# A change to a kernel

A Trainium2 kernel in Tile. Each change is traced through the code before it is run; then its result is given, and at the end why.

## The inputs

From the reference program:

~~~python
D_MODEL = 1024
BATCH = 1
SEQ = 512
DEPTH = 2
CHUNK = 64
N_META = 16
N_HEADS_A = 8
HEAD_DIM = 64
D_A = N_HEADS_A * HEAD_DIM
N_IDX_HEADS = 8
IDX_DIM = HEAD_DIM
TOPK_MAX = 256
POOL_WINDOWS = (2, 4, 8, 16)
N_POOL_GROUPS = len(POOL_WINDOWS)
D_B = D_MODEL // 2
POOL_GROUP_DIM = D_B // N_POOL_GROUPS
Q_BLOCK = 128
ROPE_THETA = 10000.0
EPS = 1e-6
NEG_INF = -1e30
IN_WIDTHS = (D_A, HEAD_DIM, HEAD_DIM, D_A, D_B, D_B, N_IDX_HEADS * IDX_DIM, IDX_DIM, N_IDX_HEADS, 2 * D_MODEL)
D_IN = sum(IN_WIDTHS)
kernel_name = 'hybrid_dsa_pool_gated_block'
_drawn_inputs = setup_inputs
def setup_inputs(seed: int = 0) -> dict:
    key = jax.random.key(seed)
    ks = jax.random.split(key, 12)
    def nrm(k, shape, scale):
        return scale * jax.random.normal(k, shape, jnp.float32)
    return {
        'x': nrm(ks[0], (BATCH, SEQ, D_MODEL), 1.0),
        'meta_tokens': nrm(ks[1], (N_META, D_MODEL), 1.0),
        'norm_gain': 1.0 + nrm(ks[2], (DEPTH, D_MODEL), 0.05),
        'w_in': nrm(ks[3], (DEPTH, D_MODEL, D_IN), D_MODEL ** -0.5),
        'q_norm_gain': 1.0 + nrm(ks[4], (DEPTH, HEAD_DIM), 0.05),
        'k_norm_gain': 1.0 + nrm(ks[5], (DEPTH, HEAD_DIM), 0.05),
        'pool_w': nrm(ks[6], (DEPTH, N_POOL_GROUPS, POOL_GROUP_DIM, POOL_GROUP_DIM), POOL_GROUP_DIM ** -0.5),
        'pool_b': nrm(ks[7], (DEPTH, D_B), 0.02),
        'pool_scale': 1.0 + nrm(ks[8], (DEPTH, D_B), 0.1),
        'w_branch_a': nrm(ks[9], (DEPTH, D_A, D_MODEL), D_A ** -0.5),
        'w_branch_b': nrm(ks[10], (DEPTH, D_B, D_MODEL), D_B ** -0.5),
        'w_out': nrm(ks[11], (DEPTH, D_MODEL, D_MODEL), D_MODEL ** -0.5),
    }
def setup_inputs(seed=0):
    import zlib
    import numpy as np
    out = dict(_drawn_inputs(seed))
    spreads = {}
    factors = {'q_norm_gain': 8.0, 'k_norm_gain': 8.0, 'pool_b': 6.016}
    for name, (base, spread) in spreads.items():
        noise = np.random.default_rng([zlib.crc32(name.encode()), seed]).standard_normal(out[name].shape)
        drawn = base * np.exp(spread * noise) if base else spread * noise
        out[name] = jnp.asarray(drawn.astype(out[name].dtype))
    for name, factor in factors.items():
        out[name] = (out[name] * factor).astype(out[name].dtype)
    return out
~~~

## The kernel

This version passes the check below. Parts that the changes do not touch are left out, as marked.

~~~python
from collections import deque
from contextlib import ExitStack, nullcontext
import concourse.bass as bass
import concourse.tile as tile
from concourse import mybir
from concourse._compat import with_exitstack
F32 = mybir.dt.float32
F32R = mybir.dt.float32r
AF = mybir.ActivationFunctionType
OP = mybir.AluOpType
AX = mybir.AxisListType
D = 1024
KT = D // 128
T = 528
NM = 16
NH = 8
HD = 64
EPS = 1e-6
BIG = 1e30
TAKEN = -3e38
IDX_SCALE = (NH ** -0.5) * (HD ** -0.5)
TOK = [(0, 16), (16, 128), (144, 128), (272, 128), (400, 128)]
HB = 272
NCOL = 968
LB = 6
PB = 4
R_ATT = (1.95, 1.7)
FULL = 1.0
CAP = 1.5
W0 = 16
LAG0 = 2
LAG1 = 2
LAG2 = 3
LAG3 = 3
FI = 6
QN = 2
R_IDX = 3
UF = 2
QI = 3
LEAD = 5
NK = [144, 272, 400, 528]
KPARTS = [[(0, 144)], [(0, 272)], [(0, 400)], [(0, 272), (272, 256)]]
KV = 200
class Metered:
    def __init__(self, engine, cost):
        self.engine, self.cost, self.us = engine, cost, 0.0
    def __getattr__(self, name):
        fn = getattr(self.engine, name)
        def call(*a, **k):
            self.us += self.cost(name, *a)
            return fn(*a, **k)
        return call
def cols(ap):
    n = 1
    for d in ap.shape[1:]:
        n *= d
    return n
def pe_cost(name, out, a, b):
    if name == "transpose":
        return 0.082 if a.dtype == F32R else 0.107
    n = cols(b)
    if a.dtype == F32R:
        return max(n / 2167, 0.107)
    return 4 * n / 2400 / (2 if out.shape[0] <= 64 else 1)
def dve_cost(name, out, a=None, *rest):
    if name == "memset":
        return 0.1
    n = max(cols(out), cols(a))
    return 0.15 + n * (0.00052 if name in ("tensor_copy", "tensor_scalar") else 0.00104)
@with_exitstack
def tile_block(ctx: ExitStack, tc: tile.TileContext, x, meta, w_in, pool_w, w_a, w_b, w_out, rows, hgain, c_tab, out):
    nc = tc.nc
    act, gp = nc.scalar, nc.gpsimd
    pe, dve = Metered(nc.tensor, pe_cost), Metered(nc.vector, dve_cost)
    one = ctx.enter_context(tc.tile_pool(name="one", bufs=1))
    wpool = ctx.enter_context(tc.tile_pool(name="wpool", bufs=2))
    tmp = ctx.enter_context(tc.tile_pool(name="tmp", bufs=2))
    psum = ctx.enter_context(tc.tile_pool(name="psum", bufs=4, space=bass.MemoryType.PSUM))
    ctx.enter_context(tc.manual_schedule(engines={mybir.EngineType.PE, mybir.EngineType.DVE}))
    def f(ap):
        return ap.bitcast(F32)
    BANKS = {"d": 3, "a": 4, "v": 1}
    def bank(tag, dt=F32):
        return psum.tile([128, 512], dt, tag=tag, name=tag, bufs=BANKS[tag])
    def w_rows(w, c0, cols):
        return w.rearrange("(k p) e -> p k e", p=128)[:, :, c0:c0 + cols]
    chunks = []
    mixed, by_dma, plain, keep = set(), set(), set(), set()
# ... lines 89 to 104 left out
    W = {"load": 0, "prep": 0, "use": 0}
    raws, ready = {}, {}
    def w_place():
# ... lines 108 to 110 left out
        raws[c] = [wpool.tile([128, kt // 2, 2048 // kt], F32, tag="raw", name="raw", bufs=4) for s in range(2)]
        return c
    def w_fetch(c, s):
        kt = chunks[c][0][0].shape[1]
        for src, o in chunks[c]:
            nc.sync.dma_start(raws[c][s][:, :, o:o + src.shape[2]], src[:, s * kt // 2:(s + 1) * kt // 2, :])
# ... lines 117 to 130 left out
    def w_prep_enqueue(casts_first=False, after=None):
# ... lines 132 to 149 left out
        def high(s):
            his[s] = split(0)
            act.copy(his[s], raws[c][s])
        def low(s):
            dve.tensor_sub(split(1), raws[c][s], f(his[s]))
            if s == 1 and c not in keep:
                del raws[c]
# ... lines 157 to 160 left out
        def minus(s):
            t = split(1)
            act.activation(t, raws[c][s], AF.Copy, scale=-1.0)
            gp.dma_start(t, raws[c][s], accum_op=OP.add)
        def plus(s):
            t = split(0)
            act.copy(t, raws[c][s])
            if s == 1:
                del raws[c]
# ... lines 170 to 176 left out
        elif c in by_dma:
            prep_q.extend((lambda: minus(0), lambda: minus(1), lambda: plus(0)))
            if c in metas:
                prep_q.append(lambda: meta_queries(metas[c], raws[c]))
# ... lines 181 to 183 left out
    def mixed_prep(c):
        r0, r1 = raws[c]
# ... lines 186 to 223 left out
        def i8():
            lo("a22")
            del raws[c]
# ... lines 227 to 237 left out
    def chunk(ahead=True):
# ... lines 239 to 241 left out
        if ahead:
            w_prep_enqueue()
        return ready.pop(c)
# ... lines 245 to 248 left out
    def later(fn, n=2):
        pend.append((count[0] + n, fn))
# ... lines 251 to 266 left out
    def group_done():
        count[0] += 1
        due = [p for p in pend if p[0] <= count[0]]
        for p in due:
            pend.remove(p)
        for p in due:
            p[1]()
        if prep_q and hold[0]:
            hold[0] -= 1
            prep_one()
        half_done()
        spare[0] += FULL * (pe.us - seen[0]) - (dve.us - seen[1])
        spare[0] = min(spare[0], CAP)
        seen[0], seen[1] = pe.us, dve.us
        while spare[0] > 0 and sel:
            before = dve.us
            try:
                next(sel[0])
            except StopIteration:
                sel.popleft()
            spare[0] -= dve.us - before
        seen[1] = dve.us
# ... lines 289 to 345 left out
    RES = [one.tile([128, KT, T], F32, tag="R", name="res")]
# ... lines 347 to 355 left out
    BV = one.tile([128, 4, 2, 64], F32, name="BV")
# ... lines 357 to 382 left out
    hhi = one.tile([128, KT, T], F32R, name="hhi")
    hlo = one.tile([128, KT, T], F32R, name="hlo")
# ... lines 385 to 387 left out
    def norm_half(l, hf, rstd, lag=1, pool=(1, 3, 5, 7)):
        a, n = (0, HB) if hf == 0 else (HB, T - HB)
        rb = bank("a")
        for t in ((0, 1, 2) if hf == 0 else (3, 4)):
            s, m = TOK[t]
            pe.transpose(rb[:, s - a:s - a + m], rstd[:m, t:t + 1].to_broadcast([m, 128]), ident[:m, :m])
        if hf == 0:
            NF[0] = [one.tile([128, 4, T], F32, tag=tag, name="nf") for tag in ("Ahi", "Alo")]
        nf = [NF[0][k // 4][:, k % 4, a:a + n] for k in range(KT)]
        for k in range(KT + lag):
            if k < KT:
                t = nf[k]
                dve.scalar_tensor_tensor(t, RES[0][:, k, a:a + n], parT[:, l * 8 + k:l * 8 + k + 1], rb[:, :n],
                                         op0=OP.mult, op1=OP.mult)
                end = act.copy(hhi[:, k, a:a + n], t)
            if k >= lag:
                j = k - lag
                (gp if j in pool else dve).tensor_sub(hlo[:, j, a:a + n], nf[j], f(hhi[:, j, a:a + n]))
        return end.ins
    def by_columns(ps, n, passes):
        for p, (h, w) in enumerate(passes):
            for k in range(KT):
                j = slice(32 * (k % 4), 32 * (k % 4) + 32)
                pe.matmul(ps[j, :n], h(k), w(k), start=p == 0 and k < 4, stop=p == len(passes) - 1 and k >= 4,
                          skip_group_check=True)
    def meta_sum(ps, n, then):
# ... lines 414 to 419 left out
        later(add, 1)
    def meta_queries(g, raw):
        ps = bank("d")
        by_columns(ps, 256, [(lambda k: NM[k // 4][:, k % 4, :], lambda k: raw[k // 4][:, k % 4, :])])
        dst = qm[:, 4 * g:4 * g + 4, :]
        later(lambda: meta_sum(ps, 256, lambda total: q_post(0, total, True, dst, g)), 1)
    def tok_group(t, w):
# ... lines 427 to 429 left out
        for h in H:
            for k in range(KT):
# ... lines 432 to 434 left out
        for k in range(KT):
            pe.matmul(ps[:m, :e], hhi[:, k, s:s + m], w[1][k][:, :e], start=False, stop=k == KT - 1)
        return ps
    def plain_mm(ps, t, k, raw):
        s, m = TOK[t]
        pe.matmul(ps[:m, :KV], NF[0][k // 4][:, k % 4, s:s + m], raw[k // 4][:, k % 4, :KV], start=k == 0,
                  stop=k == KT - 1)
    def plain_trio(raw, mid):
        pss = [bank("v"), bank("d"), bank("d")]
        for k in range(KT):
            for t in (1, 2):
                plain_mm(pss[t], t, k, raw)
        mid()
        by_columns(pss[0], KV, [(lambda k: NF[0][k // 4][:, k % 4, 0:32], lambda k: raw[k // 4][:, k % 4, :KV])])
        return pss
    def plain_group(t, raw):
        ps = bank("d")
        for k in range(KT):
            plain_mm(ps, t, k, raw)
# ... lines 454 to 456 left out
    def dense(w, mt_, a, n, rhs=H, kt=KT, late=False):
        ps = bank("d")
        c = slice(mt_ * 128, (mt_ + 1) * 128)
# ... lines 460 to 463 left out
        for e, (ww, r, k) in enumerate(steps):
            pe.matmul(ps[:, :n], ww[k][:, c], r[:, k, a:a + n], start=e == 0, stop=e == len(steps) - 1)
            if (e + 1) % (len(steps) // parts) == 0 and e + 1 < len(steps):
                (group_done if (e + 1) * 4 // len(steps) == 2 and parts == 4 else half_done)()
# ... lines 468 to 470 left out
    def kv_post(l, t, ps):
# ... lines 472 to 481 left out
        for g, (C, S) in enumerate(((Cg, Sg), (ctab, stab))):
# ... lines 483 to 486 left out
        if t:
            act.activation(V[:, t - 1, :], ps[:, 64:128], AF.Copy, scale=0.5)
            if t == 1:
                act.copy(X0["w"], ps[:, 192:200])
                later(late_weights, 1)
# ... lines 492 to 494 left out
        else:
            act.activation(VM, ps[:m, 64:128], AF.Copy, scale=0.5)
            def meta_values():
                rp = bank("a")
                pe.matmul(rp[:, :64], repl, VM, start=True, stop=True)
                for h in range(NH):
                    dve.tensor_scalar(BV[:, h // 2, h % 2, :], rp[:, :64], hmask[:, h:h + 1], None, op0=OP.mult)
            later(meta_values, 3)
# ... lines 503 to 518 left out
        later(second, 1)
        later(third, 2)
        later(trans, 4)
    def q_post(t, ps, normed, dst, g=0):
# ... lines 523 to 527 left out
        C, S = (Cg[:m, t], Sg[:m, t]) if normed else (ctab[:m, t], stab[:m, t])
# ... lines 529 to 542 left out
        if normed:
            qs = tmp.tile([128, 544], F32R, tag="L", name="qs", bufs=LB)[:, :512].rearrange("p (h c) -> p h c", h=4)
        else:
            qs = tmp.tile([128, 4, 128], F32R, tag="P", name="qs", bufs=PB)
        def second():
            if normed and t == 0:
                dve.tensor_tensor(v1, v1, rq[:m, :, None].to_broadcast([m, 4, 64]), op=OP.mult)
            act.copy(qs[:m, :, 0:64], v1)
            if normed and t:
                norms()
        def third():
            dve.tensor_sub(qs[:m, :, 64:128], v1, f(qs[:m, :, 0:64]))
        def trans():
            tp = bank("a", F32R)
            for h in range(4):
                pe.transpose(tp[:, h * 128:h * 128 + m], qs[:m, h, :], identr[:m, :m])
            act.copy(dst, f(tp).rearrange("p (h c) -> p h c", h=4)[:, :, :m])
        later(second, 1)
        later(third, QN if normed else QI)
        later(trans, QN + 1 if normed else QI + 1)
    SC = {}
    def index_steps(i, g, qS):
        n = NK[i]
        for hh in range(4):
            h = 4 * g + hh
            r = tmp.tile([128, 544], F32, tag="L", name="r", bufs=LB)
            for o, w in KPARTS[i]:
                ps = bank("a")
                pe.matmul(ps[:, :w], qS[:, hh, :], KI[0][:, 0, o:o + w], start=True, stop=False)
                pe.matmul(ps[:, :w], qS[:, hh, :], KI[0][:, 1, o:o + w], start=False, stop=True)
                e = min(w, n - o)
                act.activation(r[:, o:o + e], ps[:, :e], AF.Relu, scale=wab[:, i - 1, h:h + 1])
            later(lambda h=h, r=r: accumulate(i, h, r), 1)
            yield
    def accumulate(i, h, r):
        n = NK[i]
        if h == 0:
            SC[i] = tmp.tile([128, n], F32, tag=f"sc{i}", name=f"sc{i}", bufs=1)
            dve.tensor_scalar(SC[i], r[:, :n], wsg[:, i - 1, 0:1], 0.0, op0=OP.mult, op1=OP.add)
        else:
            dve.scalar_tensor_tensor(SC[i], r[:, :n], wsg[:, i - 1, h:h + 1], SC[i], op0=OP.mult, op1=OP.add)
        if h == NH - 1:
            dve.memset(SC[i][0:64, n - 64:n], -BIG)
            if i % 2:
                sel.append(topk_steps([i - 1, i]))
    X0 = {name: one.tile([128, n], F32, name=f"late_{name}") for name, n in (("w", NH), ("abs", 4), ("sign", 4))}
    def late_weights():
        wp = bank("a")
        w4 = X0["w"].rearrange("p (g a b) -> p a g b", g=2, a=2)
        for a in range(2):
            pe.matmul(wp[64 * a:64 * a + 64, :4].rearrange("p (g b) -> p g b", g=2), ident[:, 64:128], w4[:, a],
                      start=True, stop=True)
        act.activation(X0["abs"], wp[:, :4], AF.Abs, scale=IDX_SCALE)
        act.activation(X0["sign"], wp[:, :4], AF.Sign, scale=-1.0)
    def late_queries(g, raw):
        ps = bank("d")
        for k in range(KT):
            for a in range(2):
                pe.matmul(ps[64 * a:64 * a + 64, :128], NF[0][k // 4][:, k % 4, 80:144],
                          raw[k // 4][:, k % 4, 128 * a:128 * a + 128], start=k == 0, stop=k == KT - 1,
                          skip_group_check=True)
        def post():
            p3 = ps[:, :128].rearrange("p (h d) -> p h d", h=2)
            t1 = tmp.tile([128, HB], F32, tag="tt", name="t1", bufs=6)
            t2 = tmp.tile([128, HB], F32, tag="tt", name="t2", bufs=6)
            v1 = t1[:, :128].rearrange("p (h d) -> p h d", h=2)
            dve.tensor_tensor(v1, p3, ctab0[:, None, :].to_broadcast([128, 2, 64]), op=OP.mult)
            dve.tensor_tensor(t2[:, :128].rearrange("p (h a d) -> p h a d", h=2, a=2), swapped(ps[:, :128], 2),
                              stab0.rearrange("p (a d) -> p a d", a=2)[:, None, :, :].to_broadcast([128, 2, 2, 32]),
                              op=OP.mult)
            gp.tensor_tensor(t1[:, :128], t1[:, :128], t2[:, :128], op=OP.add)
            qs = tmp.tile([128, 2, 128], F32R, tag="P", name="qs", bufs=PB)
            dst = tmp.tile([128, 2, 128], F32R, tag="B", name="q0", bufs=8)
            def trans():
                tp = bank("a", F32R)
                for b in range(2):
                    pe.transpose(tp[:, b * 128:b * 128 + 128], qs[:, b, :], identr)
                act.copy(dst, f(tp)[:, :256].rearrange("p (h c) -> p h c", h=2))
            later(lambda: act.copy(qs[:, :, 0:64], v1), 1)
            later(lambda: dve.tensor_sub(qs[:, :, 64:128], v1, f(qs[:, :, 0:64])), QI)
            later(trans, QI + 1)
            later(lambda: fill.append(late_scores(g, dst)), FI - 1)
        later(post, 1)
    def late_scores(g, q):
        n = NK[0]
        for b in range(2):
            r = tmp.tile([128, 544], F32, tag="L", name="r", bufs=LB)
            ps = bank("a")
            pe.matmul(ps[:, :n], q[:, b, :], KI[0][:, 0, :n], start=True, stop=False)
            pe.matmul(ps[:, :n], q[:, b, :], KI[0][:, 1, :n], start=False, stop=True)
            e = 2 * g + b
            act.activation(r[:, n - 1::-1], ps[:, :n], AF.Relu, scale=X0["abs"][:, e:e + 1])
            later(lambda e=e, r=r: late_sum(e, r), 1)
            yield
    def late_sum(e, r):
        n = NK[0]
        if e == 0:
            SC[0] = tmp.tile([128, n], F32, tag="sc0", name="sc0", bufs=1)
            dve.tensor_scalar(SC[0], r[:, :n], X0["sign"][:, 0:1], 0.0, op0=OP.mult, op1=OP.add)
        else:
            dve.scalar_tensor_tensor(SC[0], r[:, :n], X0["sign"][:, e:e + 1], SC[0], op0=OP.mult, op1=OP.add)
        if e == 3:
            later(late_fold, 1)
    def late_fold():
        n = NK[0]
        ps = bank("a")
        for a in range(2):
            pe.matmul(ps[64:128, :n], ident[:, 64 * a:64 * a + 64], SC[0], start=a == 0, stop=a == 1)
        dve.memset(SC[0][0:64, 0:64], BIG)
        dve.memset(SC[0][0:64, 64:n], 0.0)
        dve.tensor_copy(SC[0][64:128, :], ps[64:128, :n])
    def topk_steps(tiles):
        for rnd in range(16):
            now = [i for i in tiles if i or rnd < 2]
            m8 = {}
            for i in now:
                m8[i] = small(8, "m8")
                dve.max(m8[i], SC[i])
            yield
            for i in now:
                dve.match_replace(SC[i], m8[i], SC[i], TAKEN)
            yield
        for i in tiles:
            dve.tensor_scalar(SC[i], SC[i], TAKEN, BIG, op0=OP.not_equal if i else OP.is_equal, op1=OP.mult)
            if i == 0:
                dve.memset(SC[0][0:64, 0:64], BIG)
        yield
    QS = {}
    SIL = {}
    split_q = []
    def attention(ensure):
        st, pvs, pms, turned = {}, {}, {}, []
        def logits(u):
            i, j = divmod(u, 4)
            if j == 0:
                ensure(i)
                pms[i] = tmp.tile([128, NH, 16], F32, tag="pm", name="pm")
# ... lines 680 to 696 left out
                    L[hh] = tmp.tile([128, 544], F32, tag="L", name="lt", bufs=LB)
                e = min(w, n - o)
                dve.tensor_tensor_reduce(L[hh][:, o:o + e], ps[:, :e], SC[i][:, n - 1::-1] if i == 0 else SC[i][:, o:o + e], 1.0,
                                         3e38 if pi == 0 else mn[:, hh:hh + 1], op0=OP.add, op1=OP.min,
                                         accum_out=mn[:, hh:hh + 1])
            dve.tensor_tensor(mn, mn, RQ[:, i, 2 * j:2 * j + 2], op=OP.mult)
            for hh in range(2):
                h = 2 * j + hh
                act.activation(L[hh][:, :n], L[hh][:, :n], AF.Exp, scale=NR[:, i, h:h + 1], bias=mn[:, hh:hh + 1],
                               accum_out=sm[:, hh:hh + 1])
            st[u] = L, sm
        def scale(u):
            i, j = divmod(u, 4)
            n = NK[i]
            L, sm = st[u]
            rs = small(2, "rs")
            dve.reciprocal(rs, sm)
            for hh in range(2):
                act.activation(L[hh][:, 16:n], L[hh][:, 16:n], AF.Copy, scale=rs[:, hh:hh + 1])
                (gp if j < 3 else dve).tensor_scalar(pms[i][:, 2 * j + hh, :], L[hh][:, 0:16], rs[:, hh:hh + 1], None, op0=OP.mult)
            st[u] = L
        def turn(u):
            i = u // 4
            L = st[u]
            pts = []
            for b0 in range(1, i + 2, 2):
                bs = [b for b in (b0, b0 + 1) if b <= i + 1]
                tp = bank("a")
                for x_, b in enumerate(bs):
                    for p in range(2):
                        c = (2 * x_ + p) * 128
                        pe.transpose(tp[:, c:c + 128], L[p][:, TOK[b][0]:TOK[b][0] + 128], ident)
                pt = tmp.tile([128, 4, 128], F32, tag="P", name="pt", bufs=PB)
                act.copy(pt[:, :2 * len(bs)], tp[:, :256 * len(bs)].rearrange("p (a c) -> p a c", c=128))
                pts.append((bs, pt))
            st[u] = pts
        def values(u):
            i, j = divmod(u, 4)
            if j == 0:
                pvs[i] = bank("v")
            for bs, pt in st.pop(u):
                for x_, b in enumerate(bs):
                    for p in range(2):
                        pe.matmul(pvs[i][64 * p:64 * p + 64, j * 128:(j + 1) * 128], V[:, b - 1, :],
                                  pt[:, 2 * x_ + p, :], start=j == 0 and b == 1, stop=False, skip_group_check=True)
        def meta_turn(i):
            tp = bank("a")
            pe.transpose(tp[:, :128], pms[i].rearrange("p h c -> p (h c)"), ident)
            pt = tmp.tile([128, 128], F32, tag="ptm", name="ptm", bufs=1)
            act.copy(pt, tp[:, :128])
            pms[i] = pt
        def meta_values(i):
            for j in range(4):
                pe.matmul(pvs[i][:, j * 128:(j + 1) * 128], BV[:, j].rearrange("p a d -> p (a d)"), pms[i],
                          start=False, stop=True, skip_group_check=True)
        def gated(i):
            s = TOK[i + 1][0]
            dst = SIL["a"][:, :, s:s + 128]
            dve.tensor_tensor(dst, pvs[i].rearrange("p (a c) -> p a c", a=4), dst, op=OP.mult)
            split_q.append((s, 128))
        for u in range(-1, 17):
            if u + 1 < 16:
                logits(u + 1)
            if 0 <= u < 16:
                scale(u)
            yield
            if u + 1 < 16:
                soft(u + 1)
            if u >= 1:
                turned.append(u - 1)
                if u % 4 == 0 or (u > 8 and u % 2 == 0):
                    while turned:
                        values(turned.pop(0))
                if u % 4 == 0:
                    meta_values(u // 4 - 1)
            yield
            if u >= 1 and u % 4 == 0:
                gated(u // 4 - 1)
            if 0 <= u < 16:
                turn(u)
                if u % 4 == 3:
                    meta_turn(u // 4)
            yield
    def meta_attn(qm):
        ps = bank("a")
        q = qm.rearrange("p h c -> p (h c)")
        pe.matmul(ps[:, :16], q, KK[:, 0, 0:16], start=True, stop=False)
        pe.matmul(ps[:, :16], q, KK[:, 1, 0:16], start=False, stop=True)
        yield
        mn, sm = small(1, "mmn"), small(1, "msm")
        lt = tmp.tile([128, 544], F32, tag="L", name="lt", bufs=LB)
        dve.tensor_reduce(mn, ps[:, :16], axis=AX.X, op=OP.min)
        act.activation(lt[:, :16], ps[:, :16], AF.Exp, scale=-1.0, bias=mn, accum_out=sm)
        yield
        rs = small(1, "mrs")
        dve.reciprocal(rs, sm)
        dve.tensor_scalar(lt[:, :16], lt[:, :16], rs, None, op0=OP.mult)
        yield
        tp = bank("a")
        pe.transpose(tp[:16, :128], lt[:, :16], ident)
        pt = tmp.tile([128, 4, 2, 16], F32, tag="P", name="pt", bufs=PB)
        act.copy(pt[:16], tp[:16, :128].rearrange("p (a b c) -> p a b c", a=4, b=2))
        yield
        pv = bank("v")
        for p in range(2):
            pe.matmul(pv[64 * p:64 * p + 64, :64], VM, pt[:16, :, p, :], start=True, stop=True)
        yield
# ... lines 804 to 807 left out
    def sums_of_h(l, s0, n2):
        ts_ = one.tile([128, 2, 2, 4, T // 2], F32R, tag="R", name="hsum")
        c0, c1 = slice(s0, s0 + n2), slice(s0 + n2, s0 + 2 * n2)
# ... lines 811 to 813 left out
        def sums(g):
            k = slice(2 * g, 2 * g + 2)
# ... lines 816 to 822 left out
        def lows(g):
            k = slice(2 * g, 2 * g + 2)
# ... lines 825 to 830 left out
        def fetch(w, g):
            if (w, g) == (0, 1):
                back[w, g] = [(slice(k, k + 1), sheet(n2, "hsheet")[:, None, :n2]) for k in (2, 3)]
            else:
                t = tmp.tile([128, T], F32, tag="B", name="hsheet", bufs=8) if w == 0 else sheet(T, "hsheet")
                back[w, g] = [(slice(2 * g, 2 * g + 2), t[:, :2 * n2].rearrange("p (k c) -> p k c", k=2))]
# ... lines 837 to 843 left out
        def low(w, g):
            for k, t in back.pop((w, g)):
# ... lines 846 to 855 left out
        operands = {
            "a11": lambda s, k: H[s][:, k, c0],
            "a12": lambda s, k: H[s][:, 4 + k, c0],
            "s4": lambda s, k: H[s][:, 4 + k, c1],
            "s1": lambda s, k: t1_[0][:, s, k, :n2],
            "s2": lambda s, k: ts_[:, 0, s, k, :n2],
# ... lines 862 to 867 left out
    def mix_gates(zb, ta, s0, n2, operands, splits, alos):
        base = popped[0] - progress[W["use"]]
        for q in range(8):
# ... lines 871 to 873 left out
            w_prep_enqueue()
# ... lines 875 to 885 left out
            def end():
                done[0] += 1
                group_done()
                while prep_q and (popped[0] < base + 9 * q + LEAD + done[0] * 9 // 7 or (q == 7 and done[0] > 4)):
                    prep_one()
            def gate(eh, t, src, in_sheet):
                j = 2 * q + eh
                cs = slice(s0 + t * n2, s0 + (t + 1) * n2)
                if q < 4:
# ... lines 895 to 897 left out
                    later(lambda: dve.scalar_tensor_tensor(d, th, 1.0, d, op0=OP.add, op1=OP.mult), 2)
                else:
                    act.activation(ta[j - KT][:, cs], src, AF.Tanh, scale=0.5)
# ... lines 901 to 908 left out
            if q >= 4:
                for j in (2 * q - KT, 2 * q + 1 - KT):
# ... lines 911 to 935 left out
            ready.pop(c)
    ss0 = one.tile([128, 5], F32, name="ss0")
    rstd = one.tile([128, 5], F32, name="rstd0")
    dve.memset(ss0, 1.0)
    def x_half(hf, after=None):
# ... lines 941 to 952 left out
        for c in (slice(0, 2), slice(2, 3)) if hf == 0 else (slice(3, 5),):
            with tc.issue_after(raised) if raised else nullcontext():
                raised = inv_rms(rstd[:, c], ss0[:, c])
        for t in (1, 0, 2) if hf == 0 else ts_:
            s, m = TOK[t]
            src = mt if t == 0 else xt[:, t - 1, :]
            kk = KT if t == 0 else 4
            for k0 in range(0, KT, kk):
                tp = bank("v" if t == 0 else "a")
                for k in range(kk):
                    c = (k0 + k) * 128
                    pe.transpose(tp[:, k * m:(k + 1) * m], src[:, c:c + 128], ident[:m, :m])
                with tc.issue_after(squared):
                    (act.copy if (t, k0) in ((1, 4), (2, 0), (3, 4), (4, 4)) else dve.tensor_copy)(
                        RES[0][:, k0:k0 + kk, s:s + m], tp[:, :kk * m].rearrange("p (k c) -> p k c", k=kk))
    x_half(0)
    tp = bank("d")
    pe.transpose(tp[:, :32], par, ident[:32, :32])
    dve.tensor_copy(parT, tp[:, :32])
    halved = norm_half(0, 0, rstd, KT, ())
    for b in range(2):
        NM.append(tmp.tile([128, 4, 32], F32, tag="pm", name="nm"))
        act.copy(NM[b], NF[0][b][:, :, 0:32])
    dve.tensor_scalar(psc, parT[:, 24:32], 0.5, None, op0=OP.mult)
    dve.tensor_reduce(fold, ident.rearrange("p (j c) -> p c j", j=4), axis=AX.X, op=OP.add)
    tables(0, True)
    hooks = {0: lambda: None}
    for l in range(2):
        full = [(0, 0, HB, 0), (1, HB, T - HB, 0)]
        halves = full if l == 0 else [(1, 16, T - 16, 0)]
        KI[0] = one.tile([128, 2, T], F32R, tag="C", name="KI")
        kept = dram.tile([128, KT, T] if l == 0 else [T - 16, D], F32, name=f"kept{l}")
        room = one.tile([128, 4, 512], F32, tag="D", name="turned") if l else None
        def turn_rows(k):
            t = room[:, k % 4]
            dve.transpose(t, RES[0][:, k, 16:])
            rows_ = kept.rearrange("(b i) f -> i b f", i=32)
            def leave():
                for a in range(4):
                    dma(rows_[:, :, k * 128 + 32 * a:k * 128 + 32 * a + 32],
                        t[32 * a:32 * a + 32].rearrange("p (b j) -> p b j", j=32))
            later(leave, 1)
        rate[0] = R_IDX
        def index_queries(t, g, w):
            qi = tmp.tile([128, 4, 128], F32R, tag="B", name="qi", bufs=8)
            ps = tok_group(t, w)
            later(lambda: q_post(t, ps, False, qi), 1)
            later(lambda: fill.append(index_steps(t - 1, g, qi)), FI)
        kv = W["use"] + 1
        pss = plain_trio(raws[kv], hooks[0])
        if l == 0:
            w_prep_enqueue(True)
        early_raw = W["use"]
        w = chunk()
        W["use"] += 1
        if l == 0:
            x_half(1, halved)
        for t in (1, 2):
            later(lambda t=t, ps=pss[t]: kv_post(l, t, ps), 1)
        later(lambda ps=pss[0]: meta_sum(ps, KV, lambda total: kv_post(l, 0, total)), 1)
        group_done()
        if l:
            hooks[1]()
        turns = deque(range(KT))
        def late_chunk(g, c):
            late_queries(g, raws.pop(c))
            w_load()
        for what, t in (("q", 1), ("q", 2), ("k", 3), ("k", 4), ("q", 3), ("q", 4)):
            if what == "k":
                ps = plain_group(t, raws[kv])
                later(lambda t=t, ps=ps: kv_post(l, t, ps), 1)
            elif t == 1:
                late_chunk(0, early_raw)
                if l == 0:
                    halved = norm_half(0, 1, rstd, LAG1)
            else:
                index_queries(t, 0, w)
            if l and turns:
                turn_rows(turns.popleft())
            group_done()
            if (what, t) == ("k", 4):
                del raws[kv]
                w_load()
                w_prep_enqueue(True, None if l else halved)
        w = chunk()
        for t in range(1, 5):
            if t == 1:
                late_chunk(1, early_raw + 2)
            else:
                index_queries(t, 1, w)
            for k in (2 * t - 2, 2 * t - 1) if l == 0 else ():
                dma(kept[:, k, :], RES[0][:, k, :])
            if l and turns:
                turn_rows(turns.popleft())
            group_done()
        s0, n2 = (0, T // 2) if l == 0 else (16, (T - 16) // 2)
        early, late, last_sum, operands = sums_of_h(l, s0, n2)
        def queries(g):
            w = chunk()
            for t in range(1, 5):
                dst = QS[t - 1, g] = tmp.tile([128, 4, 128], F32R, tag="B", name="qq", bufs=8)
                ps = tok_group(t, w)
                later(lambda t=t, ps=ps, dst=dst: q_post(t, ps, True, dst, g), 1)
                group_done()
        tables(l, False)
        sb = one.tile([128, 4, T], F32, tag="D", name="silb")
        for c in range(2):
            w = chunk()
            for mi in range(2):
                j = 2 * c + mi
                for hf, a, n, o in halves:
                    ps = dense(w, mi, a, n)
                    th = sheet(n, "th")
                    act.activation(th[:, :n], ps[:, :n], AF.Tanh, scale=0.5)
                    later(lambda th=th, ps=ps, j=j, a=a, n=n: dve.scalar_tensor_tensor(
                        sb[:, j, a:a + n], th[:, :n], 1.0, ps[:, :n], op0=OP.add, op1=OP.mult), 1)
                    group_done()
                    if hf and early:
                        early.popleft()()
        pw = tmp.tile([128, 4, 128], F32, tag="B", name="pw", bufs=8)
        nc.sync.dma_start(pw, pool_w[l].rearrange("g c d -> c g d"))
        mhi = one.tile([128, 4, T], F32R, tag="Ahi", name="mhi")
        mlo = one.tile([128, 4, T], F32R, tag="Alo", name="mlo")
        def finish(j, u, cur):
            dve.scalar_tensor_tensor(cur[:, 16:544], cur[:, 16:544], 1.0 / (2 << j), u[:, 16:544], op0=OP.mult,
                                     op1=OP.subtract)
        def mix(j, u, pj, l=l, pw=pw, sb=sb, mhi=mhi, mlo=mlo, halves=halves):
            b = parT[:, 16 + 4 * l + j:17 + 4 * l + j]
            s = psc[:, 4 * l + j:4 * l + j + 1]
            pss = []
            for hf, a, n, o in halves:
                ps = bank("a")
                pe.matmul(ps[:, :n], pw[:, j, :], pj[:, 16 + a:16 + a + n], start=True, stop=True)
                pss.append(ps)
            def second():
                for (hf, a, n, o), ps in zip(halves, pss):
                    d = sb[:, j, a:a + n]
                    dve.scalar_tensor_tensor(d, ps[:, :n], b, d, op0=OP.add, op1=OP.mult)
# ... lines 1091 to 1095 left out
            later(second, 1)
            later(third, 2)
        drain()
        for c in (1, 0):
            w = chunk()
            for mi in (1, 0):
# ... lines 1102 to 1104 left out
                for hf, a, n, o in full:
                    ps = dense(w, mi, a, n)
                    act.copy(u[:, 16 + a:16 + a + n], ps[:, :n])
                    group_done()
# ... lines 1109 to 1117 left out
                later(lambda j=j, u=u, cur=cur: finish(j, u, cur), UF + j // 2)
                later(lambda j=j, u=u, cur=cur: mix(j, u, cur), UF + 1 + j // 2)
        zb = one.tile([128, KT, T], F32, tag="C", name="zb")
# ... lines 1121 to 1124 left out
        for c in range(2):
            w = chunk()
            for mi in range(2):
                j = 2 * c + mi
                for hf, a, n, o in halves:
# ... lines 1130 to 1132 left out
                    later(lambda th=th, ps=ps, j=j, a=a, n=n: dve.scalar_tensor_tensor(
                        sa[:, j, a:a + n], th[:, :n], 1.0, ps[:, :n], op0=OP.add, op1=OP.mult), 1)
                    group_done()
# ... lines 1136 to 1151 left out
        for c in range(2):
# ... lines 1153 to 1155 left out
            for mi in range(4):
                j = 4 * c + mi
                for hf, a, n, o in halves:
# ... lines 1159 to 1162 left out
                    group_done() if hf else half_done()
# ... lines 1164 to 1168 left out
        def splits():
            while split_q:
                a, n = split_q.pop(0)
                act.copy(ahi[:, :, a:a + n], sa[:, :, a:a + n])
                alo_q.append((a, n))
        def alos(keep=0):
            while len(alo_q) > keep:
                a, n = alo_q.pop(0)
# ... lines 1177 to 1182 left out
        for c in range(2):
            w = chunk()
            for mi in range(4):
                j = 4 * c + mi
                for hf, a, n, o in (halves if l == 0 else [(0, 16, HB - 16, 0), (1, HB, T - HB, 0)]):
# ... lines 1188 to 1192 left out
                    if j < KT - 1:
# ... lines 1194 to 1196 left out
                    if hf:
                        group_done()
                if c == 0:
                    if mi == 0:
                        RES[0] = one.tile([128, KT, T] if l == 0 else [128, 4, D], F32, tag="R", name="res")
                    if l == 0:
                        for k in (2 * mi, 2 * mi + 1):
                            dma(RES[0][:, k, :], kept[:, k, :])
                    else:
                        dma(RES[0][:, mi, :], kept[128 * mi:128 * mi + 128, :])
        if l == 0:
            with tc.issue_after(pool_end.ins):
                tables(1, True)
            sq = tmp.tile([128, 544], F32, tag="L", name="sqs", bufs=LB)
            mm = one.tile([128, 5], F32, name="msq")
            dve.memset(mm, 1.0)
            def out_group(w, mi, j, halves):
                for hf, a, n, o in halves:
                    ps = dense(w, mi, a, n, late="k" if j == hf == 0 else False)
                    d = RES[0][:, j, a:a + n]
                    dve.scalar_tensor_tensor(d, ps[:, :n], 0.5, d, op0=OP.mult, op1=OP.add)
                    if j == 0:
                        act.activation(sq[:, a:a + n], d, AF.Square, scale=D ** -0.5)
                    elif j < KT - 1:
                        t = tmp.tile([128, HB], F32, tag="tt", name="tq", bufs=6)
                        act.activation(t[:, :n], d, AF.Square, scale=D ** -0.5)
                        gp.tensor_tensor(sq[:, a:a + n], sq[:, a:a + n], t[:, :n], op=OP.add)
                    else:
                        t = last[hf] = tmp.tile([128, HB], F32, tag="tt", name="tl", bufs=6)
                        act.activation(t[:, :n], d, AF.Square, scale=D ** -0.5)
                    group_done()
            last = {}
            def stats(hf):
                sp = bank("a")
                for t in ((0, 1, 2) if hf == 0 else (3, 4)):
                    s, m = TOK[t]
                    o = s - hf * HB
                    pe.matmul(sp[:m, t:t + 1], sq[:, s:s + m], ones, start=True, stop=False)
                    pe.matmul(sp[:m, t:t + 1], last[hf][:, o:o + m], ones, start=False, stop=True)
                c = slice(0, 3) if hf == 0 else slice(3, 5)
                for m, cc in ((16, slice(0, 1)), (128, slice(1, 3))) if hf == 0 else ((128, c),):
                    dve.tensor_scalar(mm[:m, cc], sp[:m, cc], EPS, None, op0=OP.add)
                inv_rms(mm[:, c], None)
            for c in range(2):
                w = chunk()
                for mi in range(2):
                    out_group(w, mi, 2 * c + mi, halves)
            w2 = chunk()
            flush_prep()
            w3 = chunk(ahead=False)
            for hs in (halves[:1], halves[1:]):
                for c, w in ((2, w2), (3, w3)):
                    for mi in range(2):
                        out_group(w, mi, 2 * c + mi, hs)
                    if c == 2 and hs[0][0] == 1:
                        w_prep_enqueue()
                if hs[0][0] == 0:
                    later(lambda: stats(0), 1)
                    later(lambda: norm_half(1, 0, mm, LAG2), 2)
            hooks = {0: lambda: stats(1), 1: lambda: norm_half(1, 1, mm, LAG3)}
        else:
            for c in range(4):
                w = chunk()
                for t in range(1, 5):
                    s, m = TOK[t]
                    rt = RES[0][:, t - 1, c * 256:(c + 1) * 256]
                    ps = bank("d")
                    steps = [(jj, k) for k in range(KT) for jj in range(3)]
                    if c == 0 and t == 1:
                        steps.sort(key=lambda e: e[1] == KT - 1)
                    for e, (jj, k) in enumerate(steps):
                        h, ww = ((hhi, w[0]), (hhi, w[1]), (hlo, w[0]))[jj]
                        pe.matmul(ps[:, :256], h[:, k, s:s + m], ww[k], start=e == 0, stop=e == len(steps) - 1)
                    ot = tmp.tile([128, HB], F32, tag="tt", name="ot", bufs=6)
                    dve.scalar_tensor_tensor(ot[:, :256], ps[:, :256], 0.5, rt, op0=OP.mult, op1=OP.add)
                    nc.sync.dma_start(out[0, s - 16:s + 112, c * 256:(c + 1) * 256], ot[:, :256])
                    group_done()
_INS = ['x', 'meta_tokens', 'w_in', 'pool_w', 'w_branch_a', 'w_branch_b', 'w_out']
_OUT = (1, 512, 1024)
_INV_FREQ = [
    0x3f800000, 0x3f3ff911, 0x3f0ff59a, 0x3ed7e89b, 0x3ea1e89b, 0x3e72d423, 0x3e361887, 0x3e088d77,
    0x3dcccccd, 0x3d99940d, 0x3d6655c2, 0x3d2cba15, 0x3d0186e3, 0x3cc2434f, 0x3c91ad39, 0x3c5a7bf2,
    0x3c23d70a, 0x3bf5b9b0, 0x3bb8449c, 0x3b8a2e77, 0x3b4f3e38, 0x3b1b690d, 0x3ae91528, 0x3aaec98e,
    0x3a83126f, 0x3a44948c, 0x3a136a16, 0x39dd1725, 0x39a5cb60, 0x3978a815, 0x393a7753, 0x390bd472]
def _tables():
    import numpy as np
    inv = np.array(_INV_FREQ, np.uint32).view(np.float32)
    ang = (np.arange(T, dtype=np.float32)[:, None] * inv[None, :]).astype(np.float64)
    cos, sin = np.cos(ang), np.sin(ang)
    c = np.concatenate([cos, cos], axis=1)
    s = np.concatenate([-sin, sin], axis=1)
    tab = np.zeros((128, NCOL), np.float32)
    tab[:, :128] = np.eye(128)
    for g in range(4):
        w = 2 << g
        tab[:, 128 + 16 * g:144 + 16 * g] = w / np.minimum(np.arange(1, 17), w)
    tab[:16, 192:320] = np.tile(np.eye(16), (1, 8))
    tab[:, 320:328] = np.repeat(np.eye(8), 16, axis=0)
    for t, (a, n) in enumerate(TOK):
        tab[:n, 328 + 64 * t:392 + 64 * t] = c[a:a + n]
        tab[:n, 648 + 64 * t:712 + 64 * t] = s[a:a + n]
    return tab
def kernel(**inputs):
    import numpy as np
    import concourse.bacc as bacc
    from concourse.bass_utils import run_bass_kernel_spmd
    nc = bacc.Bacc("TRN2", target_bir_lowering=False, num_devices=1)
    arrays, args = {}, []
    given = [(name, np.ascontiguousarray(inputs[name])) for name in _INS]
    rows = [np.asarray(inputs[n]).reshape(-1, 128) for n in ('norm_gain', 'pool_b', 'pool_scale')]
    heads = [np.asarray(inputs[n]).reshape(-1) for n in ('q_norm_gain', 'k_norm_gain')]
    given += [("rows", np.concatenate(rows)), ("head_gains", np.concatenate(heads)), ("tables", _tables())]
    for name, a in given:
        arrays[f"in_{name}_dram"] = a
# ... lines 1311 to 1316 left out
~~~

## The check

Each version is built for the chip and then run in the instruction-level simulator with its race detector on. The run must end, and the outputs must be finite and agree with the reference within bounds. A version can fail by a data race, a semaphore race, a deadlock, NaN or inf, wrong values, a read of memory that it has not written, or a refusal by the build. The simulator fills memory that was never written with NaN and refuses most reads of bytes that still belong to an earlier tile. Tile gives a tile its slot at its first write; tiles of one tag take their slots in the order in which the code first writes them, while other ready work may be reordered; a deadlock over slots is found when the kernel is built.

## Change 1, to the kernel above

~~~diff
--- before.py
+++ after.py
@@ -747,7 +747,8 @@
             pms[i] = pt
         def meta_values(i):
             for j in range(4):
-                pe.matmul(pvs[i][:, j * 128:(j + 1) * 128], BV[:, j].rearrange("p a d -> p (a d)"), pms[i],
+                r = slice(32 * j, 32 * j + 32)
+                pe.matmul(pvs[i][:, j * 128:(j + 1) * 128], BV[r, j].rearrange("p a d -> p (a d)"), pms[i][r],
                           start=False, stop=True, skip_group_check=True)
         def gated(i):
             s = TOK[i + 1][0]
~~~

### Trace

1. One hunk, in `meta_values(i)` inside `attention`. For each j in 0..3 it adds `r = slice(32 * j, 32 * j + 32)`, narrows the stationary operand from `BV[:, j]` to `BV[r, j]` and the moving operand from `pms[i]` to `pms[i][r]`. Output `pvs[i][:, j*128:(j+1)*128]` (tag "v", 1 bank), start and stop flags, and all pool tags stay.

2. Shapes. `BV` is `[128, 4, 2, 64]`, so `BV[r, j]` is [32, 2, 64], rearranged to [32, 128]. `pms[i]` at this point is the `ptm` tile `pt` of [128, 128], so `pms[i][r]` is [32, 128]. The product is K=32, M=128, N=128, output [128, 128]. The shapes agree.

3. Are the dropped rows zero? `BV[:, h // 2, h % 2, :]` is written as `rp[:, :64] * hmask[:, h]`. Table columns 320:328 are `np.repeat(np.eye(8), 16, axis=0)`, so mask column h is 1 on partitions 16h..16h+15, provided `hmask` is that column range; its binding is left out, but it is indexed `hmask[:, h:h + 1]` for 8 heads. For j=0, h=0,1: partitions 0..31. For j=1, h=2,3: 32..63. For j=3, h=6,7: 96..127. So `BV[:, j]` is nonzero only on 32j..32j+31, exactly r.

4. Do the rows of `pms[i]` follow the same order? `meta_turn` transposes `pms[i].rearrange("p h c -> p (h c)")`, so row h*16+c holds head h, meta token c. Rows 32j..32j+31 are heads 2j, 2j+1. `repl`, from `np.tile(np.eye(16), (1, 8))`, gives row 16h+c the value of token c. The omitted products are all finite numbers times zero, so the sum is unchanged in value.

5. Operand legality. Both operands start at partition 32j in {0, 32, 64, 96}, with 32 rows. The Trainium skill's TensorE page allows row tiles at 0/32/64/96 and says the row position follows where the SBUF operands start. Output starts at partition 0, M=128, a legal column position. The passing code already derives column positions from slices, as `ps[j, :n]` in `by_columns`. F32 operands on both sides are unchanged.

6. Is start partition 96 acceptable as a row position with K=32? The page lists tile positions (0,0), (32,0), (64,0), (96,0) for K=32. That covers j=3.

7. Concurrency is the new matter: the four matmuls now occupy four different row tiles and all write the bank of `pvs[i]`, all four quadrants. Before the change each used the full 128 rows. Columns are 0:128, 128:256, 256:384, 384:512 fp32, which is 512*4 = 2048 bytes, a single bank. `BANKS["v"]` is 1 and `bank` allocates [128, 512] F32, so they cannot fall in separate banks.

8. Does anything hold the second matmul until the first finishes? They are consecutive on `pe`, in a manually scheduled order, with no instruction between them. The PSUM page says different row tiles cannot access one bank at the same time, that software must synchronise them, and that a collision is raised at four or more fp32 columns per matmul; here 128 columns. The Tile notes say two TensorE instructions in one bank get queue order only, which suffices except across row tiles, and ask for a separate PSUM tile per row tile. Queue order lets tile (32,0) start a few ns after (0,0), while the first still streams 128 columns. No wait separates them.

9. Would disjoint columns save it? The collision is by bank × quadrant, not by address; the PSUM page measured disjoint columns colliding too. With M=128 every matmul writes all four quadrants, so each pair overlaps.

10. Does the existing code have such pairs elsewhere? `late_fold` uses K=128; `meta_attn` writes `pv` from `VM` and `pt[:16]`, both at row 0, one row tile, differing columns. `values` uses K=128. `by_columns` varies only the output partitions with K=128. `late_weights` uses different column tiles, which may share a bank. None of these printed places puts two different row tiles in one bank.

11. Remaining effects: accumulation flags are unchanged. `values` for j=0, b=1 uses start=True on each 64-partition half, and writes columns for all j before `meta_values` adds to them; `gated` reads a step later. `BV` and `pt` are fully written before the reads. No space changes.

12. Weighing: values, shapes and operand positions hold. The unguarded item is four back-to-back matmuls from row tiles 0, 32, 64 and 96 into one PSUM bank, occurring for every i on any schedule since they are adjacent on the queue. The expected first failure is a PSUM bank conflict reported as a race.

Verdict before the run: it fails with a data race (chance of passing: 10 in 100).

### Result

The version failed with a data race.

~~~text
PsumBankConflict: PSUM bank conflict (core 0): PE WRITE(v_2956) and the earlier PE WRITE(v_2956) both use PSUM bank 7, partitions 0-31, and nothing orders them: the earlier instruction is PE instruction #1484 and engine PE is only synchronized with PE instructions through #1447. PSUM collision: two Tensor Engine matmuls from different row tiles (stationary operands at SBUF partitions 0 and 32, tiling mode 32x128) write the same PSUM bank quadrant (partitions 0-127 and 0-127) without ordering. The PE array runs different row tiles of one tiling mode concurrently; on trn2 this is NRT error 1004 (PSUM_COLLISION) at 4 or more fp32 columns per matmul and silently wrong sums at 1-2 columns.
Prior Instruction I-2965 :  PE Matmult wait:S[Activation_49]>=272 out=[dt.float32@v_2956_set:[[512, 128], [1, 128]]] in=[dt.float32@ptm_2881_set:[[128, 32], [1, 128]], dt.float32@BV_137_set:[[512, 32], [1, 128]]] start_tensor_calc=False stop_tensor_calc=True tile_size=(32, 128) tile_position=(0, 0) 
Current Instruction I-2966 :  PE Matmult out=[dt.float32@v_2956_set+128:[[512, 128], [1, 128]]] in=[dt.float32@ptm_2881_set+4096:[[128, 32], [1, 128]], dt.float32@BV_137_set+16512:[[512, 32], [1, 128]]] start_tensor_calc=False stop_tensor_calc=True tile_size=(32, 128) tile_position=(32, 0) 
~~~

## Trying a fix

Steps 7 to 9 found it: prior I-2965 at tile_position=(0, 0) and current I-2966 at (32, 0) write `v_2956`, bank 7, unordered. A repair needs one row tile for all four products; `BANKS` already spends all eight banks. Rows 0:32 of `BV[:, 0]` serve every j.

~~~diff
--- before.py
+++ after.py
@@ -354,5 +354,5 @@
     Cg = one.tile([128, 5, 64], F32, name="Cg")
     Sg = one.tile([128, 5, 64], F32, name="Sg")
-    BV = one.tile([128, 4, 2, 64], F32, name="BV")
+    BV = one.tile([32, 2, 64], F32, name="BV")
     RQ = one.tile([128, 4, NH], F32, name="RQ")
     qm = one.tile([128, NH, 16], F32R, name="qm")
@@ -498,6 +498,6 @@
                 rp = bank("a")
                 pe.matmul(rp[:, :64], repl, VM, start=True, stop=True)
-                for h in range(NH):
-                    dve.tensor_scalar(BV[:, h // 2, h % 2, :], rp[:, :64], hmask[:, h:h + 1], None, op0=OP.mult)
+                for h in range(2):
+                    dve.tensor_scalar(BV[:, h, :], rp[:32, :64], hmask[:32, h:h + 1], None, op0=OP.mult)
             later(meta_values, 3)
         gp.tensor_tensor(t1[:m, :128], t1[:m, :128], t2[:m, :128], op=OP.add)
@@ -742,12 +742,14 @@
         def meta_turn(i):
             tp = bank("a")
-            pe.transpose(tp[:, :128], pms[i].rearrange("p h c -> p (h c)"), ident)
-            pt = tmp.tile([128, 128], F32, tag="ptm", name="ptm", bufs=1)
-            act.copy(pt, tp[:, :128])
+            for j in range(4):
+                pe.transpose(tp[:32, j * 128:(j + 1) * 128],
+                             pms[i][:, 2 * j:2 * j + 2, :].rearrange("p h c -> p (h c)"), ident)
+            pt = tmp.tile([32, 512], F32, tag="ptm", name="ptm", bufs=1)
+            act.copy(pt, tp[:32, :])
             pms[i] = pt
         def meta_values(i):
             for j in range(4):
-                r = slice(32 * j, 32 * j + 32)
-                pe.matmul(pvs[i][:, j * 128:(j + 1) * 128], BV[r, j].rearrange("p a d -> p (a d)"), pms[i][r],
+                pe.matmul(pvs[i][:, j * 128:(j + 1) * 128], BV.rearrange("p a d -> p (a d)"),
+                          pms[i][:, j * 128:(j + 1) * 128],
                           start=False, stop=True, skip_group_check=True)
         def gated(i):
~~~

All four 32-row products now start at partition 0, so one row tile writes the bank and queue order suffices. Each head pair is transposed into rows 0:32 and its own 128 columns. `ptm` grows from 512 to 2048 bytes per partition, while `BV` shrinks from 2048 to 512, so the total holds. The risks are a left-out use of `BV` and the changed `pe.us` and `dve.us`, which can move selection steps; both look small. Chance of passing: 85 in 100.

The patched version passed the check.

The run confirms that K = 32 products at one row position pass; it was not on a chip. The patch cures the fault, with no added wait. It keeps the narrowed contraction and gives up the 32j operand slices, at the price of three more transposes per `meta_turn(i)`. The pass bears out the forecast's two risks as harmless here, though no run tested the `BV` shrink alone. One row tile was not the only repair, as the forecast has it: the four row tiles may also write the bank if each waits for the one before. The 128-row products of `values` write that bank too, and neither run reports a conflict with them. Reusing rows 0:32 for every j rests on the left-out bindings of `hmask` and `repl`.

## Why change 1 failed

The deciding rule is in the Trainium skill's PSUM page: different row tiles of one tiling mode may not write one bank × quadrant at the same time, and software must order them. Before the change each of these matmuls was K = 128, a single full-height row tile, so queue order was enough. The fault is not the simulator's alone: for such row tiles the page measured error 1004 on trn2.

The trace in hindsight. Step 8 decided it, and the message confirms it.

Step 9 holds, but the measurement with disjoint columns that it cites paired two different engines. For TensorE row tiles of one tiling mode the page says only one bank × quadrant, with error 1004 at 4 or more columns and silently wrong sums at 1-2. The message supports the step for row tiles: outputs at +0 and +128 are disjoint columns, and the check still reports a conflict.

Steps 3 and 4 rest on left-out bindings of `hmask` and `repl`. Step 3 says so; step 4 takes `repl` from the table without saying so. The first result does not test whether the dropped products were zero. The patched version drops the same products and its outputs agree with the reference within bounds, which supports steps 3 and 4.

Step 10's "differing columns" for `meta_attn` is true only of column tiles of the array: `pv[64 * p:64 * p + 64, :64]` writes the same PSUM columns on different partitions. Its conclusion holds, because both matmuls are one row tile.

The trace named no second fault, and the run of the patched version showed none.

To carry over. When a change narrows or moves the contraction rows of matmuls, read the start partitions of the operands as row tiles and check that no two different row tiles of one tiling mode write one PSUM bank quadrant without a wait or an explicit drain between them, even at disjoint columns.
